# A change to a kernel

A Trainium2 kernel in Tile. Each change is traced through the code before it is run; then its result is given, and at the end why.

## The inputs

From the reference program:

~~~python
D_MODEL = 1024
BATCH = 1
SEQ = 1024
DEPTH = 1
GRID_W = 64
CTX_LEN = 256
N_HEADS = 8
N_KV_HEADS = 2
HEAD_DIM = 64
GQA_GROUP = N_HEADS // N_KV_HEADS
ATT_WIDTH = N_HEADS * HEAD_DIM
KV_WIDTH = N_KV_HEADS * HEAD_DIM
CONV_WIDTH = D_MODEL - ATT_WIDTH
CONV_GROUPS = 8
CONV_K = 3
WINDOW = 128
BLOCK = 128
ROPE_THETA = 10000.0
N_EXPERTS = 16
EC_CAPACITY_FACTOR = 2
D_EXPERT = 1024
EPS = 1e-6
IN_WIDTH = ATT_WIDTH + 2 * KV_WIDTH + 3 * CONV_WIDTH
SPLIT_POINTS = [ATT_WIDTH, ATT_WIDTH + KV_WIDTH, ATT_WIDTH + 2 * KV_WIDTH,
                ATT_WIDTH + 2 * KV_WIDTH + CONV_WIDTH, ATT_WIDTH + 2 * KV_WIDTH + 2 * CONV_WIDTH]
kernel_name = "hybrid_dit_swa_shortconv_ecmoe"
_drawn_inputs = setup_inputs
def setup_inputs(seed: int = 0) -> dict:
    key = jax.random.key(seed)
    ks = jax.random.split(key, 17)
    D = D_MODEL
    nrm = jax.random.normal
    f32 = jnp.float32
    return {
        "x": nrm(ks[0], (BATCH, SEQ, D), f32),
        "c": nrm(ks[1], (BATCH, D), f32),
        "ctx": nrm(ks[2], (BATCH, CTX_LEN, D), f32),
        "c_ctx": nrm(ks[3], (D,), f32),
        "w_ada": nrm(ks[4], (DEPTH, D, 6 * D), f32) * (0.5 * D ** -0.5),
        "b_ada": nrm(ks[5], (DEPTH, 6 * D), f32) * 0.01,
        "g_mix": 1.0 + 0.1 * nrm(ks[6], (DEPTH, D), f32),
        "w_in": nrm(ks[7], (DEPTH, D, IN_WIDTH), f32) * D ** -0.5,
        "conv_w": nrm(ks[8], (DEPTH, CONV_K, CONV_WIDTH), f32) * CONV_K ** -0.5,
        "sink": nrm(ks[9], (DEPTH, N_HEADS), f32),
        "w_out": nrm(ks[10], (DEPTH, D, D), f32) * D ** -0.5,
        "g_ffn": 1.0 + 0.1 * nrm(ks[11], (DEPTH, D), f32),
        "w_router": nrm(ks[12], (DEPTH, D, N_EXPERTS), f32) * D ** -0.5,
        "w_gate": nrm(ks[13], (DEPTH, N_EXPERTS, D, D_EXPERT), f32) * D ** -0.5,
        "w_up": nrm(ks[14], (DEPTH, N_EXPERTS, D, D_EXPERT), f32) * D ** -0.5,
        "w_down": nrm(ks[15], (DEPTH, N_EXPERTS, D_EXPERT, D), f32) * D_EXPERT ** -0.5,
        "g_final": 1.0 + 0.1 * nrm(ks[16], (D,), f32),
    }
def setup_inputs(seed=0):
    import zlib
    import numpy as np
    out = dict(_drawn_inputs(seed))
    spreads = {}
    factors = {'ctx': 3.72, 'b_ada': 4.745, 'sink': 8.0, 'g_ffn': 3.268}
    for name, (base, spread) in spreads.items():
        noise = np.random.default_rng([zlib.crc32(name.encode()), seed]).standard_normal(out[name].shape)
        drawn = base * np.exp(spread * noise) if base else spread * noise
        out[name] = __import__('jax').numpy.asarray(drawn.astype(out[name].dtype))
    for name, factor in factors.items():
        out[name] = (out[name] * factor).astype(out[name].dtype)
    return out
~~~

## The kernel

This version passes the check below. Parts that the changes do not touch are left out, as marked.

~~~python
import math
from contextlib import ExitStack
import numpy as np
import concourse.bass as bass
import concourse.tile as tile
from concourse import mybir
from concourse._compat import with_exitstack
F32 = mybir.dt.float32
F32R = mybir.dt.float32r
BF = mybir.dt.bfloat16
I32 = mybir.dt.int32
AF = mybir.ActivationFunctionType
OP = mybir.AluOpType
AX = mybir.AxisListType
ET = mybir.EngineType
D = 1024
S = 1024
CTX = 256
NH = 8
HD = 64
NE = 16
CAP = 128
EPS = 1e-6
NT = S // 128
KC = D // 128
QW = 512
BG0, CG0, HV0 = 768, 1280, 1792
NEG = -1.0e30
NSLOT = 21
NW4 = 3
class Slots:
    def __init__(self, pool, n):
        self.pool = pool
        self.free_list = list(range(n))
        self.count = 0
        self.names = {}
    def get(self, shape, dtype, name, slot=None):
        assert slot is not None or self.free_list, sorted(self.names.values())
        i = self.free_list.pop(0) if slot is None else slot
        self.count += 1
        self.names[i] = name
        t = self.pool.tile([128, 2048], dtype, tag=f"slot{i}", name=f"{name}_{self.count}")
        return shaped(t, shape), i
    def put(self, *slots):
        for s in slots:
            assert s not in self.free_list
            self.free_list.append(s)
            self.names.pop(s, None)
def shaped(t, shape):
    v = t[:, :math.prod(shape)]
    if len(shape) == 2:
        v = v.rearrange("p (a b) -> p a b", a=shape[0])
    elif len(shape) == 3:
        v = v.rearrange("p (a b c) -> p a b c", a=shape[0], b=shape[1])
    return v
def weave(streams):
    left = [[g, 0.0, total] for g, total in streams]
    while left:
        s = min(left, key=lambda q: q[1] / q[2])
        try:
            s[1] += next(s[0])
        except StopIteration:
            left.remove(s)
def steps(*gens):
    for g in gens:
        yield from g
@with_exitstack
def tile_layer(ctx, tc, x, c, cx, c_ctx, w_ada, b_ada, g_mix, w_in, conv_w, sink, w_out, g_ffn,
               w_router, w_gate, w_up, w_down, g_final, rope, amask, ident_in, triu_in, iota_in, out):
    nc = tc.nc
    consts = ctx.enter_context(tc.tile_pool(name="consts", bufs=1))
    big = ctx.enter_context(tc.tile_pool(name="big", bufs=1))
    work = ctx.enter_context(tc.tile_pool(name="work", bufs=1))
    psum = ctx.enter_context(tc.tile_pool(name="psum", bufs=1, space=bass.MemoryType.PSUM))
    dram = ctx.enter_context(tc.tile_pool(name="dram", bufs=1, space=bass.MemoryType.DRAM))
    ctx.enter_context(tc.manual_schedule(engines={ET.PE}))
    slots = Slots(big, NSLOT)
    x_t = x.rearrange("o (t p) d -> (o t) p d", p=128)
    cx_t = cx.rearrange("o (t p) d -> (o t) p d", p=128)
# ... lines 80 to 83 left out
    rows_d = dram.tile([4, D], F32, name="rows_d")
    h2_d = dram.tile([S, D], F32, name="h2_d")
    acc_d = dram.tile([S, D], F32, name="acc_d")
    def w4(name, shape=(1024,), dtype=F32, tag="w4"):
        return shaped(work.tile([128, 1026 if dtype != BF else 2052], dtype, tag=tag, bufs=NW4, name=name), shape)
    def wm(name, shape=(1024,), dtype=F32):
        return w4(name, shape, dtype, "wm")
    def p2(i, name):
        return psum.tile([128, 2, 512], F32, tag=f"P{i}", name=name)
    def p1(i, name):
        return psum.tile([128, 512], F32, tag=f"C{i}", name=name)
    flip = [0]
    def p1n(name, n=2):
        flip[0] = (flip[0] + 1) % n
        return p1(flip[0], name)
    mm = nc.tensor.matmul
    def load_pair(src, i, name):
        t, s = slots.get((2, D), F32, name)
        nc.sync.dma_start(t, src.rearrange("o (t p) d -> p (o t) d", p=128)[:, 2 * i:2 * i + 2, :])
        return t, s
    ctx_tiles = load_pair(cx, 0, "cxt")
    ident = consts.tile([128, 128], F32, name="ident")
    nc.sync.dma_start(ident, ident_in)
    small = consts.tile([128, 128], F32, name="small")
# ... lines 108 to 113 left out
    for k in range(KC):
        t, s = slots.get((2 * D,), F32, "wa")
        nc.sync.dma_start(t, wada_k[k][:, 0:2 * D])
        wa.append((t, s))
    wkv_r, s_wkvr = slots.get((8, 256), F32, "wkvr")
    nc.sync.dma_start(wkv_r, win_v[:, :, QW:768])
    xp = [load_pair(x, i, "xt") for i in range(2)]
    ropet = work.tile([128, NT, 3, 32], F32, tag="early", name="ropet")
    nc.sync.dma_start(ropet, rope)
    ssq = consts.tile([128, 16], F32, name="ssq")
    rstd = consts.tile([128, 16], F32, name="rstd")
    ntmp = consts.tile([128, 2, 16], F32, name="ntmp")
    ntmi = consts.tile([128, 16], I32, name="ntmi")
    ones_b = consts.tile([128, 128], BF, name="ones_b")
    nc.vector.memset(ones_b, 1.0)
    sel = consts.tile([128, 4, 4], F32, name="sel")
# ... lines 130 to 132 left out
    smallT = consts.tile([128, 52], F32, name="smallT")
# ... lines 134 to 138 left out
    silu_c = consts.tile([128, 16], F32, name="silu_c")
    nc.scalar.activation(silu_c, smallT[:, 0:16], AF.Silu)
    cst = consts.tile([128, 8, 4], F32R, name="cst")
    for j in range(2):
        sl = silu_c[:, 8 * j:8 * j + 8]
        nc.vector.tensor_copy(cst[:, :, 2 * j], sl)
        nc.vector.tensor_tensor(cst[:, :, 2 * j + 1], sl, cst[:, :, 2 * j].bitcast(F32), op=OP.subtract)
    def rms(t, col, junk):
        nc.scalar.activation(junk, t, AF.Square, accum_out=ssq[:, col:col + 1])
        h, a = [ntmp[:, i, col:col + 1] for i in range(2)]
        y = rstd[:, col:col + 1]
        nc.vector.tensor_scalar(h, ssq[:, col:col + 1], 0.5 / D, 0.5 * EPS, op0=OP.mult, op1=OP.add)
        nc.vector.tensor_scalar(ntmi[:, col:col + 1], h.bitcast(I32), 1, None, op0=OP.logical_shift_right)
        nc.vector.tensor_scalar(y.bitcast(I32), ntmi[:, col:col + 1], -1, 0x5f3759df - 0x400000 - 2 ** 31,
                                op0=OP.mult, op1=OP.add)
        for _ in range(3):
            nc.vector.tensor_scalar(a, y, y, h, op0=OP.mult, op1=OP.mult)
            nc.vector.tensor_scalar(y, a, 1.5, y, op0=OP.subtract, op1=OP.mult)
    def newton(c0, n):
        h, a, y = ntmp[:, 0, c0:c0 + n], ntmp[:, 1, c0:c0 + n], rstd[:, c0:c0 + n]
        nc.vector.tensor_scalar(h, ssq[:, c0:c0 + n], 0.5 / D, 0.5 * EPS, op0=OP.mult, op1=OP.add)
        nc.vector.tensor_scalar(ntmi[:, c0:c0 + n], h.bitcast(I32), 1, None, op0=OP.logical_shift_right)
        nc.vector.tensor_scalar(y.bitcast(I32), ntmi[:, c0:c0 + n], -1, 0x5f3759df - 0x400000 - 2 ** 31,
                                op0=OP.mult, op1=OP.add)
        for _ in range(3):
            nc.vector.tensor_tensor(a, y, y, op=OP.mult)
            nc.vector.tensor_tensor(a, a, h, op=OP.mult)
            nc.vector.scalar_tensor_tensor(y, a, 1.5, y, op0=OP.subtract, op1=OP.mult)
    def norm_tiles(pairs, c0):
        n = 2 * len(pairs)
        for i in range(n):
            nc.scalar.activation(w4("junk"), pairs[i // 2][0][:, i % 2], AF.Square, accum_out=ssq[:, c0 + i:c0 + i + 1])
        newton(c0, n)
        for i in range(n):
            t = pairs[i // 2][0][:, i % 2]
            nc.vector.tensor_scalar(t, t, rstd[:, c0 + i:c0 + i + 1], None, op0=OP.mult)
    def split(name, src, shape):
        hi, s1 = slots.get(shape, F32R, name + "h")
        lo, s2 = slots.get(shape, F32R, name + "l")
        nc.scalar.copy(hi, src)
        nc.vector.tensor_tensor(lo, src, hi.bitcast(F32), op=OP.subtract)
        return hi, lo, s1, s2
    pm = [p2(0, "pm0"), p2(1, "pm1")]
    for k in range(KC):
        t, s = wa[k]
        hi, lo, s1, s2 = split("wa", t, (2 * D,))
        for w, first, last in ((hi, k == 0, False), (lo, False, k == KC - 1)):
            for n in range(4):
                mm(pm[n // 2][:4, n % 2, :], cst[:, k, :], w[:, n * 512:(n + 1) * 512], start=first, stop=last)
        slots.put(s, s1, s2)
        if k == 2:
            norm_tiles([ctx_tiles], 8)
    norm_tiles(xp, 0)
    xp += [load_pair(x, 2 + i, "xt") for i in range(2)]
    mrow = slots.get((4, 512), F32, "mrow")
    for n in range(4):
        (nc.scalar.copy if n % 2 else nc.vector.tensor_copy)(mrow[0][:4, n], pm[n // 2][:4, n % 2, :])
    pmT = p1n("pmT")
    mflat = mrow[0].rearrange("p a b -> p (a b)")
    for j in range(16):
        nc.tensor.transpose(pmT[:, 4 * j:4 * j + 4], mflat[:4, j * 128:(j + 1) * 128], ident[:4, :4])
    slots.put(mrow[1])
    mparts = work.tile([128, 16, 2, 2], F32, tag="sa", name="mparts")
    nc.vector.tensor_copy(mparts.rearrange("p j a b -> p (j a b)"), pmT[:, :64])
    pmTv = work.tile([128, 16, 2], F32, tag="lgT", name="pmTv")
    nc.vector.tensor_tensor(pmTv, mparts[:, :, :, 0], mparts[:, :, :, 1], op=OP.add)
    mshift = consts.tile([128, 8, 2], F32, name="mshift")
    mscale = consts.tile([128, 8, 2], F32, name="mscale")
# ... lines 207 to 210 left out
    sinkb = consts.tile([128, NH], F32, name="sinkb")
    sink8 = consts.tile([128, NH], F32, name="sink8")
    nc.sync.dma_start(sinkb, sink.partition_broadcast(128).rearrange("p o h -> p (o h)"))
    nc.vector.tensor_scalar(sink8, sinkb, 8.0, None, op0=OP.mult)
    def hT_slots(n, name):
        return [slots.get((4, n), F32R, name + a) for a in ("h", "l", "h", "l")]
    def build_hT(tiles, j, hT, k, mem=None):
        n = 128 * len(tiles)
        ps = p1n("ps_xt", 3)
        for i, t in enumerate(tiles):
            nc.tensor.transpose(ps[:, i * 128:(i + 1) * 128], t[:, k * 128:(k + 1) * 128], ident)
        hf = mem[:, k % 4] if mem is not None else w4("hf", (n,), tag=("w4", "wm")[k % 2])
        hi, lo = hT[2 * (k // 4)][0][:, k % 4], hT[2 * (k // 4) + 1][0][:, k % 4]
        if k % 2:
            nc.scalar.activation(hf, ps[:, :n], AF.Identity, scale=mscale[:, k, j:j + 1], bias=mshift[:, k, j:j + 1])
            nc.vector.tensor_copy(hi, hf)
            nc.vector.tensor_tensor(lo, hf, hi.bitcast(F32), op=OP.subtract)
        else:
            nc.vector.tensor_scalar(hf, ps[:, :n], mscale[:, k, j:j + 1], mshift[:, k, j:j + 1],
                                    op0=OP.mult, op1=OP.add)
            nc.scalar.copy(hi, hf)
            nc.gpsimd.tensor_tensor(lo, hf, hi.bitcast(F32), op=OP.subtract)
    def hl(hT, k, tok):
        g, kk = divmod(k, 4)
        return hT[2 * g][0][:, kk, tok], hT[2 * g + 1][0][:, kk, tok]
    kcv, s_kc = slots.get((1536,), F32R, "kcv")
    KCx = kcv[:, 0:1024].rearrange("p (a b c) -> p a b c", a=2, b=2)
    VCx = kcv[:, 1024:1536].rearrange("p (a b) -> p a b", a=2)
    vx, s_vx = slots.get((8, 256), F32R, "vx")
    KX, s_kx = zip(*[slots.get((2, S), F32R, "kx") for _ in range(2)])
    wkv_h, wkv_l, skv1, skv2 = split("wkv", wkv_r, (8, 256))
    slots.put(s_wkvr)
    def proj_kv(hT, banks, k):
        for i in range(2 * len(banks)):
            hi, lo = hl(hT, k, slice(i * 128, (i + 1) * 128))
            ps = banks[i // 2][:, (i % 2) * 256:(i % 2) * 256 + 256]
            mm(ps, hi, wkv_h[:, k], start=k == 0 and i % 2 == 0, stop=False, skip_group_check=True)
            mm(ps, hi, wkv_l[:, k], start=False, stop=False, skip_group_check=True)
            mm(ps, lo, wkv_h[:, k], start=False, stop=k == KC - 1 and i % 2 == 1, skip_group_check=True)
    def rotary(v, t0, nt, n):
        t12 = w4("t12", (2, nt * n * HD))
        out1, t2 = t12[:, 0], t12[:, 1]
        for i in range(nt):
            m = slice(i * n * HD, (i + 1) * n * HD)
            tab = ropet[:, t0 + i:t0 + i + 1]
            nc.vector.tensor_tensor(out1[:, m].rearrange("p (h d) -> p h d", d=32), v[i].rearrange("p (h d) -> p h d", d=32),
                                    tab[:, :, 0].to_broadcast([128, 2 * n, 32]), op=OP.mult)
            nc.vector.tensor_tensor(t2[:, m].rearrange("p (h d) -> p h d", d=HD), v[i].rearrange("p (h d) -> p h d", d=HD),
                                    tab[:, 0, 1:3].rearrange("p a b -> p (a b)").unsqueeze(1).to_broadcast([128, n, HD]),
                                    op=OP.mult)
        o, t = [q.rearrange("p (h d) -> p h d", d=HD) for q in (out1, t2)]
        nc.vector.tensor_tensor(o[:, :, 0:32], o[:, :, 0:32], t[:, :, 32:64], op=OP.add)
        nc.vector.tensor_tensor(o[:, :, 32:64], o[:, :, 32:64], t[:, :, 0:32], op=OP.add)
        return out1
    def kv_post(bank, vdst, t0):
        v2 = bank.rearrange("p (t c) -> p t c", t=2)
        for i in range(2):
            vin = v2[:, i, 128:256].rearrange("p (a c) -> p a c", a=2)
            vd = vdst[:, i].rearrange("p (a b c) -> p a b c", a=2, b=2)
            nc.scalar.copy(vd[:, :, 0], vin)
            nc.vector.tensor_tensor(vd[:, :, 1], vin, vd[:, :, 0].bitcast(F32), op=OP.subtract)
        if t0 is None:
            k1 = w4("k1", (256,))
            nc.vector.tensor_copy(k1.rearrange("p (t c) -> p t c", t=2), v2[:, :, 0:128])
        else:
            k1 = rotary([v2[:, i, 0:128] for i in range(2)], t0, 2, 2)
        kp = w4("kp", (2, 4, 128), F32R)
        kin = k1.rearrange("p (a b) -> p a b", a=4)[:, :, None, :].to_broadcast([128, 4, 2, HD])
        hi, lo = [kp[:, a].rearrange("p a (b c) -> p a b c", b=2) for a in range(2)]
        nc.scalar.copy(hi, kin)
        nc.vector.tensor_tensor(lo, kin, hi.bitcast(F32), op=OP.subtract)
        return kp
    def kv_turn(kp, kdst):
        for a in range(2):
            pk = p1n("pk", 3)
            for kv in range(2):
                for i in range(2):
                    nc.tensor.transpose(pk[:, (2 * kv + i) * 128:(2 * kv + i + 1) * 128],
                                        kp[:, a, 2 * i + kv].bitcast(F32), ident)
            nc.scalar.copy(kdst[a], pk.rearrange("p (b c) -> p b c", b=2))
    def turn_later(half, kps):
        for i, kp in enumerate(kps):
            t = 4 * half + 2 * i
            kv_turn(kp, [KX[a][:, :, t * 128:(t + 2) * 128] for a in range(2)])
    LAG = 3
    hcT = hT_slots(256, "hcT")
    hT = [hT_slots(512, "hT")]
    bank0, bank1 = p2(0, "ps_kv0"), p2(1, "ps_kv1")
    banks = [[p1(3, "ps_ckv")]] + [[b[:, 0], b[:, 1]] for b in (bank0, bank1)]
    feeds = [([ctx_tiles[0][:, i] for i in range(2)], 1, hcT), ([xp[i // 2][0][:, i % 2] for i in range(4)], 0, hT[0])]
    wq = []
    def wq_split(i):
        g, j = divmod(i, 2)
        if j == 0:
            wq.append([slots.get((4, 512), F32R, "wq" + a) for a in "hl"])
        hi, lo, src = [v[:, 2 * j:2 * j + 2] for v in (wq[g][0][0], wq[g][1][0], wqr[g][0])]
        nc.scalar.copy(hi, src)
        nc.vector.tensor_tensor(lo, src, hi.bitcast(F32), op=OP.subtract)
        if j == 1:
            slots.put(wqr[g][1])
    wqr, kps = [], {}
    def kv_stream():
        for i in range(3 * KC + LAG):
            n, k = divmod(i, KC)
            if i == 2 * KC:
                slots.put(xp[0][1], xp[1][1])
                hfs, s_hfs = slots.get((4, 512), F32, "hfs")
            if n < 3:
                build_hT(*feeds[n], k, hfs if n == 2 else None)
            m, k = divmod(i - LAG, KC)
            if m >= 0:
                proj_kv(feeds[m][2], banks[m], k)
            yield 1.74 if n else 0.9
            if i == KC - 1:
                norm_tiles(xp[2:], 4)
            if i == KC + 1:
                slots.put(ctx_tiles[1])
            if i == KC + LAG:
                slots.put(*[s for _, s in hcT])
                kps[2] = kv_post(banks[0][0], VCx, None)
                hT.append(hT_slots(512, "hT"))
                feeds.append(([xp[2 + i // 2][0][:, i % 2] for i in range(4)], 0, hT[1]))
                for g in range(2):
                    r, s_ = slots.get((4, 512), F32, "wqr")
                    nc.sync.dma_start(r, win_v[:, 4 * g:4 * g + 4, 0:QW])
                    wqr.append((r, s_))
            if i == KC + LAG + 4:
                kv_turn(kps[2], [KCx[:, a] for a in range(2)])
            if i == 2 * KC + LAG:
                kps[0] = [kv_post(banks[1][i], vx[:, 2 * i:2 * i + 2], 2 * i) for i in range(2)]
            if i == 2 * KC + LAG + 6:
                turn_later(0, kps[0])
            if i == 2 * KC + 1:
                wq_split(0)
                wq_split(1)
            if i == 3 * KC:
                slots.put(xp[2][1], xp[3][1], s_hfs)
                wq_split(2)
                wq_split(3)
        slots.put(skv1, skv2)
        kps[1] = [kv_post(banks[2][i], vx[:, 4 + 2 * i:6 + 2 * i], 4 + 2 * i) for i in range(2)]
    maskt = work.tile([128, 768], BF, tag="mp", name="maskt")
    nc.sync.dma_start(maskt, amask)
    mrows = p2(0, "mrows")
    def mod_row(r, acc):
        for k in range(KC):
            wt = wm("wmod")
            nc.sync.dma_start(wt, wada_k[k][:, (2 + r) * D:(3 + r) * D])
            if r % 2:
                dst = wt if k else acc
                nc.scalar.activation(dst, wt, AF.Copy, scale=silu_c[:, k:k + 1])
                if k:
                    nc.gpsimd.tensor_tensor(acc, acc, wt, op=OP.add)
            elif k == 0:
                nc.vector.tensor_scalar(acc, wt, silu_c[:, 0:1], None, op0=OP.mult)
            else:
                nc.vector.scalar_tensor_tensor(acc, wt, silu_c[:, k:k + 1], acc, op0=OP.mult, op1=OP.add)
            yield 1
    def mod_stream():
        yield 18
        accs = []
        def sums(j):
            for r in (2 * j, 2 * j + 1):
                for n in range(2):
                    mm(mrows[:4, n], sel[:, r], accs[j][0][:, r % 2, n * 512:(n + 1) * 512], start=r == 0, stop=r == 3)
            slots.put(accs[j][1])
        for j in range(2):
            accs.append(slots.get((2, D), F32, "acc"))
            g = [mod_row(2 * j + i, accs[j][0][:, i]) for i in range(2)]
            for k in range(KC):
                for q in g:
                    yield next(q)
                if j == 1 and k == 2:
                    sums(0)
        bias = w4("bias")
        nc.sync.dma_start(bias[0:4], b_ada[:, 2 * D:6 * D].rearrange("o (r f) -> (o r) f", r=4))
        yield 3
        yield 3
        sums(1)
        nc.vector.tensor_tensor(bias[0:4], mrows[:4].rearrange("p a b -> p (a b)"), bias[0:4], op=OP.add)
        nc.sync.dma_start(rows_d, bias[0:4])
    qT = []
    qs_of = {}
    def q_proj(t):
        half, i = divmod(t, 4)
        ps = p2(1, "ps_q")[:, 0] if t % 2 else p1(3, "ps_q")
        for k in range(KC):
            hi, lo = hl(hT[half], k, slice(i * 128, (i + 1) * 128))
            g, kk = divmod(k, 4)
            mm(ps, hi, wq[g][0][0][:, kk], start=k == 0, stop=False)
            mm(ps, hi, wq[g][1][0][:, kk], start=False, stop=False)
            mm(ps, lo, wq[g][0][0][:, kk], start=False, stop=k == KC - 1)
            yield 0.65
        t1 = rotary([ps], t, 1, 8)
        qs = w4("qs", (8, 2, HD), F32R)
        tv = t1.rearrange("p (h d) -> p h d", d=HD)
        nc.scalar.copy(qs[:, :, 0, :], tv)
        nc.vector.tensor_tensor(qs[:, :, 1, :], tv, qs[:, :, 0, :].bitcast(F32), op=OP.subtract)
        qs_of[t] = qs
    def q_turn(t):
        if t % 2 == 0:
            qT.append(slots.get((2, 8, 128), F32R, "qT"))
        qs = qs_of.pop(t)
        for g in range(2):
            pq = p1n("pq", 3)
            for h in range(4):
                nc.tensor.transpose(pq[:, h * 128:(h + 1) * 128],
                                    qs[:, 4 * g + h].rearrange("p a b -> p (a b)").bitcast(F32), ident)
            nc.scalar.copy(qT[-1][0][:, t % 2, 4 * g:4 * g + 4].rearrange("p a b -> p (a b)"), pq)
    def q_stream():
        for t in range(NT):
            for i, c in enumerate(q_proj(t)):
                yield c
                if t and i == 5:
                    q_turn(t - 1)
                    yield 0.9
                if t == 0 and i == 7:
                    turn_later(1, kps[1])
                    yield 1.8
    weave([(steps(kv_stream(), q_stream()), 95.0), (mod_stream(), 64.0)])
    for r in wq:
        slots.put(r[0][1], r[1][1])
    attT = {}
    negm = consts.tile([128, NT, NH], F32, name="negm")
    mx = consts.tile([128, NT, NH], F32, name="mx")
    esum = consts.tile([128, NT, NH], F32, name="esum")
    rec = consts.tile([128, NT, NH], F32, name="rec")
    prob = {}
    def geometry(b):
        blocks = [t for t in (b - 1, b, b + 1) if 0 <= t < NT]
        return blocks, 128 * (2 + len(blocks))
    def scores(u):
        b, hp = divmod(u, 4)
        kv = hp // 2
        blocks, W = geometry(b)
        loc = slice(blocks[0] * 128, (blocks[-1] + 1) * 128)
        sm2, s_sm = slots.get((2, 640), F32, "sm")
        for i in range(2):
            h = 2 * hp + i
            ps = p2(0, "ps_s")
            st = qT[b // 2][0][:, b % 2, h]
            for a in range(2):
                mm(ps[:, 0, 256:512], st, KCx[:, a, kv, :], start=a == 0, stop=a == 1)
            for a in range(2):
                mm(ps[:, 1, 0:W - 256], st, KX[a][:, kv, loc], start=a == 0, stop=a == 1)
            sm = sm2[:, i, :W]
            src = ps.rearrange("p a b -> p (a b)")[:, 256:256 + W]
            dst = sm
            if b == 0:
                mk = maskt.rearrange("p (a b) -> p a b", a=2)[:, :, 0:256]
                dst, src = [v.rearrange("p (a b) -> p a b", a=2) for v in (sm, src)]
            else:
                mk = maskt[:, 0:W]
            nc.vector.tensor_tensor_reduce(dst, src, mk, op0=OP.add, op1=OP.max, scale=1.0,
                                           scalar=sink8[:, h:h + 1], accum_out=mx[:, b, h:h + 1])
            nc.vector.tensor_scalar(negm[:, b, h:h + 1], mx[:, b, h:h + 1], -0.125, None, op0=OP.mult)
            nc.scalar.activation(sm, sm, AF.Exp, bias=negm[:, b, h:h + 1], scale=0.125,
                                 accum_out=esum[:, b, h:h + 1])
            yield 0.55
# ... lines 470 to 480 left out
    def values(u):
# ... lines 482 to 488 left out
        def flush():
            pth, js = pending.pop(0)
            for n, j in enumerate(js):
                vt = (VCx[:, j] if j < 2 else vx[:, blocks[j - 2]])[:, kv * 128:(kv + 1) * 128]
                for a in range(2):
                    mm(po, vt, pth[:, a, n * 256:(n + 1) * 256], start=j == 0 and a == 0, stop=j == nb - 1 and a == 1)
            return 0.22 * len(js)
        for j0 in range(0, nb, 2):
            js = list(range(j0, min(j0 + 2, nb)))
            n = 256 * len(js)
            ptf[0] ^= 1
            pt = p1(2 + ptf[0], "pt")
            for q, j in enumerate(js):
                for i in range(2):
                    nc.tensor.transpose(pt[:, (2 * q + i) * 128:(2 * q + i + 1) * 128],
                                        sm2[:, i, j * 128:(j + 1) * 128], ident)
            pth = w4("pth", (2, 512), F32R)
            nc.scalar.copy(pth[:, 0, :n], pt[:, :n])
            nc.vector.tensor_tensor(pth[:, 1, :n], pt[:, :n], pth[:, 0, :n].bitcast(F32), op=OP.subtract)
            pending.append((pth, js))
            yield 0.22 * len(js)
            if len(pending) > 1:
                yield flush()
        slots.put(s_sm)
        while pending:
            yield flush()
        if b // 4 not in attT:
            attT[b // 4] = slots.get((4, 512), F32, "attT")
        up = work.tile([64, 2, 128], F32, tag="up", name="up")
        nc.scalar.copy(up.rearrange("p b c -> p (b c)"), po[64:128])
        pov = po.rearrange("p (b c) -> p b c", b=2)
        for par in range(2):
            dst = attT[b // 4][0][64 * par:64 * par + 64, hp, (b % 4) * 128:(b % 4 + 1) * 128]
            nc.vector.tensor_tensor(dst, pov[:64, par], up[:, par], op=OP.add)
        if b % 2 and hp == 3:
            slots.put(qT[b // 2][1])
    rt = {}
    def router_consts():
        triu = consts.tile([128, 128], BF, name="triu")
        nc.sync.dma_start(triu, triu_in)
        iota1 = consts.tile([128, 128], F32, name="iota1")
        nc.sync.dma_start(iota1, iota_in[:, 0:128])
        tokid = consts.tile([128, 1], F32, name="tokid")
        nc.sync.dma_start(tokid, iota_in[:, 128:129])
        wr = consts.tile([128, 8, NE], F32, name="wr")
        nc.sync.dma_start(wr, w_router.rearrange("o (k p) e -> p (o k) e", p=128))
        modT = work.tile([24, 128], F32, tag="sa", name="modT")
        for i, src in enumerate((rows_d[1], rows_d[2], g_ffn[0])):
            nc.sync.dma_start(modT[8 * i:8 * i + 8], src.rearrange("(k p) -> k p", p=128))
        yield
        pmod = p1(2, "pmod")
        nc.tensor.transpose(pmod[:, :24], modT, ident[:24, :24])
        b2T = consts.tile([128, KC], F32, name="b2T")
        s2T = consts.tile([128, KC], F32, name="s2T")
# ... lines 543 to 549 left out
        lbias = consts.tile([128, NE], F32, name="lbias")
# ... lines 551 to 553 left out
        rt.update(triu=triu, iota1=iota1, tokid=tokid, wr=wr, lbias=lbias)
    def attention():
        rc = router_consts()
        for u in range(4 * NT + 1):
            if u == 2:
                q_turn(NT - 1)
            if 20 <= u < 24:
                next(rc, None)
            gens = ([scores(u)] if u < 4 * NT else []) + ([values(u - 1)] if u else [])
            while gens:
                for g in list(gens):
                    try:
                        yield next(g)
                    except StopIteration:
                        gens.remove(g)
# ... lines 569 to 571 left out
    def conv_load(i):
        if i >= 12:
            return
        f, part = divmod(i, 3)
        raw = wm("wcr", (8, 128))
        c0 = conv_col[part] + f * 128
        nc.sync.dma_start(raw, win_v[:, :, c0:c0 + 128])
        wsp, s_w = slots.get((2, 8, 128), F32R, "wcs")
        nc.scalar.copy(wsp[:, 0], raw)
        nc.gpsimd.tensor_tensor(wsp[:, 1], raw, wsp[:, 0].bitcast(F32), op=OP.subtract)
        conv_w_of[i] = (wsp, s_w)
    def conv():
        st = {}
        conv_load(0)
        for i in range(12):
            f, part = divmod(i, 3)
            conv_load(i + 1)
            wsp, s_w = conv_w_of.pop(i)
            if part == 0:
                st["cg"] = wm("cg", (2, 512))
                st["u"] = wm("u", (S + 2,))
                nc.vector.memset(st["u"][:, 0:1], 0.0)
                nc.vector.memset(st["u"][:, S + 1:S + 2], 0.0)
            for half in range(2):
                ps = p1n("ps_cv")
                for k in range(KC):
                    hi, lo = hl(hT[half], k, slice(0, 512))
                    mm(ps, wsp[:, 0, k], hi, start=k == 0, stop=False)
                    mm(ps, wsp[:, 0, k], lo, start=False, stop=False)
                    mm(ps, wsp[:, 1, k], hi, start=False, stop=k == KC - 1)
                    yield 0.65
                tok = slice(half * 512, (half + 1) * 512)
                if part == 0:
                    nc.scalar.copy(st["cg"][:, half], ps)
                elif part == 1:
                    nc.vector.tensor_tensor(st["u"][:, 1 + half * 512:1 + (half + 1) * 512], ps, st["cg"][:, half],
                                            op=OP.mult)
                else:
                    if f // 2 not in cvT:
                        cvT[f // 2] = slots.get((2, S), F32, "cvT")
                    nc.vector.tensor_tensor(cvT[f // 2][0][:, f % 2, tok], ps, st["y"][:, tok], op=OP.mult)
            slots.put(s_w)
            if part == 1:
                y = st["cg"].rearrange("p a b -> p (a b)")
                u = st["u"]
                nc.gpsimd.tensor_scalar(y, u[:, 0:S], convT_w[:, f:f + 1], None, op0=OP.mult)
                for j in (1, 2):
                    nc.vector.scalar_tensor_tensor(y, u[:, j:j + S], convT_w[:, 4 * j + f:4 * j + f + 1], y,
                                                   op0=OP.mult, op1=OP.add)
                st["y"] = y
    def bcast_row(dst, src):
        nc.sync.dma_start(dst, src.partition_broadcast(128))
    crow = {}
    wo = {}
    ah_of = {}
    def wo_load(kk):
        r, s_r = slots.get((2, D), F32, "wor")
        nc.sync.dma_start(r, wout_v[:, 2 * kk:2 * kk + 2, :])
        nc.gpsimd.tensor_tensor(r, r, crow["gt1"][:, None, :].to_broadcast([128, 2, D]), op=OP.mult)
        wo[kk] = [r, s_r]
    def wo_split(kk):
        r, s_r = wo[kk]
        wo[kk] = split("wo", r, (2, D))
        slots.put(s_r)
    def attended(t, parts):
        half, i = divmod(t, 4)
        if t not in ah_of:
            ah_of[t] = slots.get((2, 8, 128), F32R, "ah")
        ah = ah_of[t][0]
        for k0, n in parts:
            if k0 == 0:
                src = attT[half][0][:, :, i * 128:(i + 1) * 128]
            else:
                src = cvT[(k0 - 4) // 2][0][:, k0 % 2:k0 % 2 + n, t * 128:(t + 1) * 128]
            nc.scalar.copy(ah[:, 0, k0:k0 + n], src)
            nc.gpsimd.tensor_tensor(ah[:, 1, k0:k0 + n], src, ah[:, 0, k0:k0 + n].bitcast(F32), op=OP.subtract)
    def prepare():
        slots.put(s_kc, s_vx, *s_kx)
        crow["a"], crow["sa"] = slots.get((2, D), F32, "rowsA")
        crow["gt1"] = crow["a"][:, 0]
        bcast_row(crow["gt1"], rows_d[0])
        wo_load(0)
        yield 4
        wo_split(0)
        attended(0, ((0, 4),))
        wo_load(1)
        yield 8
        wo_split(1)
        attended(0, ((4, 2),))
        yield 6
        wo_load(2)
        yield 4
    weave([(steps(attention(), prepare()), 124), (conv(), 12 * 10.4)])
    late = [slots.free_list.pop(0) for _ in range(len(slots.free_list))]
    slots.put(*[s for _, s in hT[0]])
    slots.free_list += late
    slots.put(*[s for _, s in hT[1]])
    wo_load(3)
    wo_split(2)
    attended(0, ((6, 2),))
    wo_split(3)
    rowsb, s_rows1 = crow["a"], crow["sa"]
    rowsc, s_rows2 = slots.get((2, D), F32, "rowsB")
    GT1, S2, B2, GT2 = rowsb[:, 0], rowsb[:, 1], rowsc[:, 0], rowsc[:, 1]
    bcast_row(B2, rows_d[1])
    bcast_row(S2, rows_d[2])
    bcast_row(GT2, rows_d[3])
    gf = wm("gf")
    bcast_row(gf, g_ffn[0])
    nc.vector.scalar_tensor_tensor(S2, S2, 1.0, gf, op0=OP.add, op1=OP.mult)
    triu, iota1, tokid, wr, lbias = [rt[k] for k in ('triu', 'iota1', 'tokid', 'wr', 'lbias')]
    aff = consts.tile([128, NT, 32], F32, name="aff")
    nc.vector.memset(aff, 0.0)
    vals = work.tile([128, NT, NE, 8], BF, tag="early", name="vals")
    nc.vector.memset(vals, 0.0)
    res = consts.tile([128, NE], F32, name="res")
    srt = {}
    L = consts.tile([NE, 2, 128], F32, name="L")
    nc.vector.memset(L[:, 0], -1.0)
    lcur = [0]
    h2_of, x2_of = {}, {}
    def project(t):
        if t not in ah_of:
            attended(t, ((0, 4), (4, 2), (6, 2)))
        ah, s_ah = ah_of.pop(t)
        xt = w4("xres")
        nc.sync.dma_start(xt, x_t[t])
        x2_of[t] = xt
        h2_of[t] = wm("h2")
        po = p2(t % 2, "po")
        def chunk(k, ns):
            hi, lo = ah[:, 0, k], ah[:, 1, k]
            wh, wl = wo[k // 2][0][:, k % 2], wo[k // 2][1][:, k % 2]
            for a, w, first, last in ((hi, wh, k == 0, False), (hi, wl, False, False), (lo, wh, False, k == KC - 1)):
                for n in ns:
                    mm(po[:, n], a, w[:, n * 512:(n + 1) * 512], start=first, stop=last)
        def residual(n):
            cols = slice(n * 512, (n + 1) * 512)
            nc.vector.tensor_tensor(xt[:, cols], po[:, n], xt[:, cols], op=OP.add)
        if t < NT - 1:
            for k in range(KC):
                chunk(k, (0, 1))
                yield
            slots.put(s_ah)
            with tc.high_priority():
                for n in range(2):
                    residual(n)
                rms(xt, t, h2_of[t])
        else:
            for k in range(KC):
                chunk(k, (0,))
                if k % 2:
                    yield
            with tc.high_priority():
                residual(0)
                nc.scalar.activation(h2_of[t][:, 0:512], xt[:, 0:512], AF.Square, accum_out=ssq[:, t:t + 1])
            for k in range(KC):
                chunk(k, (1,))
                if k % 2:
                    yield
            slots.put(s_ah)
            with tc.high_priority():
                residual(1)
                nc.scalar.activation(h2_of[t][:, 512:1024], xt[:, 512:1024], AF.Square, accum_out=ssq[:, 8:9])
# ... lines 736 to 739 left out
    def finish_h2(t):
        h2, xt = h2_of.pop(t), x2_of.pop(t)
        nc.scalar.activation(h2, xt, AF.Copy, scale=rstd[:, t:t + 1])
        nc.gpsimd.tensor_tensor(h2, h2, S2, op=OP.mult)
        nc.gpsimd.tensor_tensor(h2, h2, B2, op=OP.add)
        nc.sync.dma_start(h2_d[t * 128:(t + 1) * 128, :], h2)
    x2T_of, plT_of = {}, {}
    def turn_x2(t, g):
        if g == 0:
            x2T_of[t] = wm("x2T")
        ph = p1(2 + g, "ph")
        for k in range(4 * g, 4 * g + 4):
            nc.tensor.transpose(ph[:, (k % 4) * 128:(k % 4 + 1) * 128], x2_of[t][:, k * 128:(k + 1) * 128], ident)
        nc.scalar.copy(x2T_of[t][:, g * 512:(g + 1) * 512], ph)
    def logits(t, g):
        if g == 0:
            plT_of[t] = p1(0, "plT")
        for k in range(4 * g, 4 * g + 4):
            mm(plT_of[t][:NE, :128], wr[:, k, :], x2T_of[t][:, k * 128:(k + 1) * 128], start=k == 0, stop=k == KC - 1)
    def route(t):
        if t < NT - 1:
# ... lines 761 to 765 left out
            logits(t, 1)
        else:
            logits(t, 1)
        plT = plT_of[t]
        lgT = work.tile([NE, 128], F32, tag="lgT", name="lgT")
# ... lines 771 to 775 left out
        sc = work.tile([128, 4], F32, tag="sc", bufs=2, name="sc")
        a_t = aff[:, t, 0:NE]
        nc.vector.scalar_tensor_tensor(a_t, pl[:, :NE], rstd[:, t:t + 1], lbias, op0=OP.mult, op1=OP.add)
        nc.vector.tensor_reduce(sc[:, 1:2], a_t, axis=AX.X, op=OP.max, negate=True)
        nc.scalar.activation(a_t, a_t, AF.Exp, bias=sc[:, 1:2], accum_out=sc[:, 2:3])
        nc.vector.reciprocal(sc[:, 3:4], sc[:, 2:3])
# ... lines 782 to 784 left out
    def keep_values(t):
        v, a_t = vals[:, t], aff[:, t, 0:NE]
        nc.gpsimd.memset(v[:, :, 0], float(128 * t))
        nc.gpsimd.tensor_copy(v[:, :, 1], tokid[:, 0:1].to_broadcast([128, NE]))
        nc.gpsimd.tensor_copy(v[:, :, 2], a_t)
        nc.gpsimd.tensor_tensor(res, a_t, v[:, :, 2], op=OP.subtract)
        nc.gpsimd.tensor_copy(v[:, :, 3], res)
        nc.gpsimd.tensor_tensor(v[:, :, 4], res, v[:, :, 3], op=OP.subtract)
    def half_cleaners(cur, other, s):
        while s:
            a, b = [v.rearrange("p (n two s) -> p n two s", two=2, s=s) for v in (cur, other)]
            nc.vector.tensor_tensor(b[:, :, 0], a[:, :, 0], a[:, :, 1], op=OP.max)
            nc.vector.tensor_tensor(b[:, :, 1], a[:, :, 0], a[:, :, 1], op=OP.min)
            cur, other = other, cur
            s //= 2
        return cur
    def sort(t0, n):
        P = 32 * n
        pa = p1(1, "pa")
        nc.tensor.transpose(pa[:P, :128], aff[:, t0:t0 + n, :].rearrange("p a b -> p (a b)"), ident)
        a = work.tile([128, 128], F32, tag="sa", name="sa")
        nc.vector.tensor_scalar(a[:P, 0:64], pa[:P, 0:64], -1.0, None, op0=OP.mult)
        nc.vector.tensor_copy(a[:P, 64:128], pa[:P, 64:128])
        s = work.tile([128, 128], F32, tag="ss", bufs=2, name="ss")
# ... lines 809 to 818 left out
        for j in range(n):
            srt[t0 + j] = s[32 * j:32 * j + NE]
    def merge(t):
        xq = work.tile([NE, 128], F32, tag="xq", name="xq")
        if t < NT - 1:
            nc.scalar.copy(xq, srt[t])
        else:
            xq = srt[t]
        cur = L[:, lcur[0]]
# ... lines 828 to 830 left out
        if t == NT - 1:
            return
        half_cleaners(nxt, cur, 64)
        lcur[0] ^= 1
# ... lines 835 to 842 left out
    def after(load, ins):
        tc.add_manual_dep(load.ins, ins.ins.name,
                          mybir.DependencyInfo(mybir.DependencyClass.Sync, mybir.DependencyReason.DATA), reason="order")
    def pump(keep):
        got = []
        while todo and len(slots.free_list) > keep:
            m, e, kk = todo.pop(0)
            t, s = slots.get((2, D), F32, "raw")
            ld = (nc.sync.dma_start(t, wsrc[m][0, e, kk * 256:(kk + 1) * 256, :].rearrange("(k p) f -> p k f", p=128)))
            if gates.get((m, e, kk)):
                after(ld, gates[m, e, kk])
            got.append(ld)
            loaded[m, e, kk] = (t, s)
        return got
    pump(2)
    def merges(ts):
        for t in ts:
            merge(t)
        return
        yield
    batches = {3: (0, 3), 5: (3, 2), 6: (5, 1), 7: (6, 1)}
    for t in range(NT):
# ... lines 865 to 867 left out
        if t in batches:
            t0, n = batches[t]
            side += [sort(t0, n), merges(range(t0, t0 + n))]
        side = steps(*side)
# ... lines 872 to 901 left out
    thr = consts.tile([NE, 1], F32, name="thr")
# ... lines 903 to 905 left out
    M = consts.tile([128, NT, 2, NE], BF, name="M")
# ... lines 907 to 916 left out
    above = work.tile([128, NE], BF, tag="got", bufs=2, name="above")
# ... lines 918 to 920 left out
    pos = work.tile([128, NT, 2, NE], F32, tag="mp", name="pos")
    nc.vector.tensor_tensor(pos, pfv, M, op=OP.mult)
    nc.vector.tensor_tensor(pos[:, :, 0, :], pos[:, :, 0, :], pos[:, :, 1, :], op=OP.add)
    idx = consts.tile([128, NE], I32, name="idx")
    gate_w = consts.tile([128, NE], F32, name="gate_w")
    onehot = {}
    def choose_mask(e):
        oh = wm("oh", (1024,), BF).rearrange("p (a b) -> p a b", a=NT)
        if e < 3:
            nc.vector.tensor_tensor(oh, iota1[:, None, :].to_broadcast([128, NT, 128]),
                                    pos[:, :, 0, e].unsqueeze(2).to_broadcast([128, NT, 128]), op=OP.is_equal)
        else:
            for t in range(NT):
                nc.gpsimd.tensor_scalar(oh[:, t], iota1, pos[:, t, 0, e:e + 1], None, op0=OP.is_equal)
        onehot[e] = oh
    def choose(e):
        oh = onehot.pop(e)
        pi = p1(0, "pi")
        for t in range(NT):
            mm(pi[:, 0:8], oh[:, t], vals[:, t, e, :], start=t == 0, stop=t == NT - 1)
        with nc.allow_low_precision("whole numbers"):
            found = nc.vector.tensor_reduce(idx[:, e:e + 1], pi[:, 0:2], axis=AX.X, op=OP.add)
        nc.vector.tensor_reduce(gate_w[:, e:e + 1], pi[:, 2:5], axis=AX.X, op=OP.add)
        return found
    def transpose_split(src, name):
        s = xslots.pop(0)
        dst, _ = slots.get((2, 8, 128), F32R, name, slot=s)
        for g in range(2):
            ps = p1(g, name + "p")
            for k in range(4):
                nc.tensor.transpose(ps[:, k * 128:(k + 1) * 128], src[:, (4 * g + k) * 128:(4 * g + k + 1) * 128], ident)
            d = dst[:, 0, 4 * g:4 * g + 4].rearrange("p a b -> p (a b)")
            nc.scalar.copy(d, ps)
            nc.vector.tensor_tensor(dst[:, 1, 4 * g:4 * g + 4].rearrange("p a b -> p (a b)"), ps, d.bitcast(F32),
                                    op=OP.subtract)
        return dst, s
# ... lines 957 to 971 left out
    def expert_mm(m, e, a_hl, ps):
        for k in range(KC):
            if (m, e, k) not in whl:
                split_rows(m, e, k)
            w, pair = whl.pop((m, e, k))
            for a, j, first, last in ((0, 0, k == 0, False), (0, 1, False, False), (1, 0, False, k == KC - 1)):
                for n in range(2):
                    mm(ps[n], a_hl[:, a, k], w[:, j, n * 512:(n + 1) * 512], start=first, stop=last)
            wpairs.append(pair)
            if k % 2:
                yield
    st = {}
    xrow = {}
    def gather(e):
        xr = wm("xr")
        nc.gpsimd.indirect_dma_start(out=xr, out_offset=None, in_=h2_d[:, :],
                                     in_offset=bass.IndirectOffsetOnAxis(ap=idx[:, e:e + 1], axis=0))
        xrow[e] = xr
    def turn_x(e):
        st[e] = {"x": transpose_split(xrow.pop(e), "xT")}
    def turn_h(e):
        st[e]["hT"] = transpose_split(st[e].pop("h"), "hTt")
    def gate_part(e):
        pg = p2(0, "pg")
        yield from expert_mm("g", e, st[e]["x"][0], [pg[:, 0], pg[:, 1]])
        h = w4("hid")
        nc.scalar.activation(h, pg.rearrange("p a b -> p (a b)"), AF.Silu)
        st[e]["h"] = h
    def up_part(e):
        xT, s_x = st[e]["x"]
        pu = p2(1, "pu")
        yield from expert_mm("u", e, xT, [pu[:, 0], pu[:, 1]])
        xslots.append(s_x)
        h = st[e]["h"]
        nc.vector.tensor_tensor(h, h, pu.rearrange("p a b -> p (a b)"), op=OP.mult)
    py_of = {}
    def weighted(e, py):
        y = w4("yt")
        for n in range(2):
            cols = slice(n * 512, (n + 1) * 512)
            nc.vector.scalar_tensor_tensor(y[:, cols], py[n], gate_w[:, e:e + 1], GT2[:, cols],
                                           op0=OP.mult, op1=OP.mult)
        return y
    def down_part(e):
        hTt, s_h = st.pop(e)["hT"]
        py = [p1(2 + n, "py") for n in range(2)]
        yield from expert_mm("d", e, hTt, py)
        xslots.append(s_h)
        if e < NE - 1:
            y = weighted(e, py)
            nc.gpsimd.indirect_dma_start(out=acc_d[:, :],
                                         out_offset=bass.IndirectOffsetOnAxis(ap=idx[:, e:e + 1], axis=0),
                                         in_=y, in_offset=None, compute_op=OP.add)
        else:
            py_of[e] = py
    def run(gen, at=(), do=()):
        for i, _ in enumerate(gen):
            for a, d in zip(at, do):
                if a == i:
                    d()
# ... lines 1032 to 1046 left out
        def ahead():
            choose(e + 2)
            gather(e + 2)
            if e + 3 < NE:
                choose_mask(e + 3)
# ... lines 1052 to 1059 left out
    eps = consts.tile([128, 1], F32, name="eps")
# ... lines 1061 to 1064 left out
    def inverse(c0, n):
        cs = slice(c0, c0 + n)
        h, r, q = ntmp[:, 0, cs], ntmp[:, 1, cs], rstd[:, cs]
        nc.scalar.activation(r, ssq[:, cs], AF.Sqrt, scale=1.0 / D, bias=eps)
        nc.vector.tensor_scalar(h, ssq[:, cs], -0.5 / D, -0.5 * EPS, op0=OP.mult, op1=OP.add)
        nc.vector.reciprocal(r, r)
        nc.vector.tensor_tensor(q, r, r, op=OP.mult)
        nc.vector.tensor_tensor(q, q, h, op=OP.mult)
        nc.vector.scalar_tensor_tensor(q, q, 1.5, r, op0=OP.add, op1=OP.mult)
    accs = []
    def squares(i):
        for j in range(2):
            nc.scalar.activation(w4("junk"), accs[i][:, j], AF.Square, accum_out=ssq[:, 2 * i + j:2 * i + j + 1])
    def finish(i):
        acc = accs[i]
        for j in (1, 0):
            r = rstd[:, 2 * i + j:2 * i + j + 1]
            if j and i < 3:
                nc.scalar.activation(acc[:, j], acc[:, j], AF.Copy, scale=r)
                nc.gpsimd.tensor_tensor(acc[:, j], acc[:, j], gfin, op=OP.mult)
            else:
                nc.vector.scalar_tensor_tensor(acc[:, j], acc[:, j], r, gfin, op0=OP.mult, op1=OP.mult)
        nc.sync.dma_start(out_t[2 * i:2 * i + 2].rearrange("t p d -> p t d"), acc)
# ... lines 1088 to 1129 left out
_INS = ['x', 'c', 'ctx', 'c_ctx', 'w_ada', 'b_ada', 'g_mix', 'w_in', 'conv_w', 'sink', 'w_out', 'g_ffn',
        'w_router', 'w_gate', 'w_up', 'w_down', 'g_final']
_OUTS = [((1, 1024, 1024), 'float32')]
def kernel(**inputs):
# ... lines 1134 to 1140 left out
    for name, a in given:
        arrays[f"in_{name}_dram"] = a
        args.append(nc.dram_tensor(f"in_{name}_dram", a.shape, _mybir.dt.from_np(a.dtype), kind="ExternalInput").ap())
    for i, (shape, dtype) in enumerate(_OUTS):
        dt = _mybir.dt.from_np(np.dtype(dtype))
        args.append(nc.dram_tensor(f"out_{i}_dram", shape, dt, kind="ExternalOutput").ap())
# ... lines 1147 to 1152 left out
~~~

## The check

Each version is built for the chip and then run in the instruction-level simulator with its race detector on. The run must end, and the outputs must be finite and agree with the reference within bounds. A version can fail by a data race, a semaphore race, a deadlock, NaN or inf, wrong values, a read of memory that it has not written, or a refusal by the build. The simulator fills memory that was never written with NaN and refuses most reads of bytes that still belong to an earlier tile. Tile gives a tile its slot at its first write; tiles of one tag take their slots in the order in which the code first writes them, while other ready work may be reordered; a deadlock over slots is found when the kernel is built.

## Change 1, to the kernel above

~~~diff
--- before.py
+++ after.py
@@ -26,8 +26,8 @@
 QW = 512
 BG0, CG0, HV0 = 768, 1280, 1792
 NEG = -1.0e30
-NSLOT = 21
-NW4 = 3
+NSLOT = 22
+NW4 = 2
 class Slots:
     def __init__(self, pool, n):
         self.pool = pool
~~~

### Trace

1. The diff has one hunk with two constants.
 - `NSLOT` 21 → 22: `Slots` over pool `big` gets one more tag, `slot21`, of `[128, 2048]` 4-byte elements, which is 8192 bytes per partition.
 - `NW4` 3 → 2: `w4` and `wm` allocate with `bufs=NW4`, so tags `w4` and `wm` each drop from three slots to two. Each slot is 1026 fp32, or 2052 bf16, per partition (4104 bytes). No shape, PSUM bank or index changes.

2. Space. One slot adds 8192 bytes; two removed buffers free 2 × 4104 = 8208, before padding. The net is about zero, so no sum is needed.

3. `NSLOT`. `self.free_list = list(range(n))` gains index 21. `get` asserts only that the list is not empty, and one more entry cannot make that fail. The explicit `slot=s` path draws from `xslots`, whose filling lines are left out. Tags are created by name, so index 21 gets its own storage.

4. Tag `w4` in `kv_stream`: do two `kv_post` calls need three slots? At i = 19, `kps[0]` writes t12, kp0, t12', kp1. The t12' tile reuses t12's slot; kp1 must wait for kp0, which is freed by the transposes of `turn_later(0, kps[0])` at i = 25. Does anything on PE before those transposes need kp1 or a later `w4` tile? `build_hT` for n = 2 takes `hfs` as `mem`, and `proj_kv` reads `hT` and `wkv_h`. In `turn_later`, kp0's transposes come before kp1's, so kp0 frees its slot first. This closes.

5. `kps[2]`, i = 11 to 15: kp holds one slot, and `hf` at i = 12 and i = 14 uses the other in turn, needing only its own transposes and copies. `kps[1]` is like step 4: `turn_later(1, kps[1])` runs at t = 0, i = 7, before that tile's `rotary`. Both close.

6. `q_stream` alone: `rotary` writes t12 and then `qs = w4("qs", ...)`; qs is freed by `q_turn(t - 1)` at i = 5 of the next tile, before the next `rotary`. Two slots suffice, with none spare.

7. `mod_stream` also takes a `w4` tile: `bias = w4("bias")`. It is written by DMA, then read by the add after `sums(1)`, then by the DMA to `rows_d`. Between allocation and `sums(1)` stand two `yield 3`. Which q tiles fall between?
 - `kv_stream` costs 8 × 0.9 + 19 × 1.74 = 40.26. Tile t = 0 costs 5.2 + 1.8, ending at 47.26. Each later tile costs 8 × 0.65 + 0.9 = 6.1, so t = 4 ends at 71.66 and t = 5 at 77.76.
 - `mod_stream` yields 18 and then 32 ones, which makes 50. `weave` resumes it once the first stream exceeds 50/64 × 95 = 74.22. The first stream reaches 74.26 after i = 3 of t = 5, and bias is coded there.
 - The next resumptions come above 53/64 × 95 = 78.67 and 56/64 × 95 = 83.125. The latter codes `sums(1)`.

8. Slots of `w4` from there. qs4 holds one slot; bias takes the other, freed by t12 of t = 4. `q_turn(4)` (after 75.56) frees qs4. On resumption at 77.76, t12 of t = 5 takes that slot. Then qs5 needs a slot: one is t12, which is read by qs5's own writes `nc.scalar.copy(qs[:, :, 0, :], tv)` and the subtract; the other is bias.

9. Who frees bias? The add reading `mrows`, after the matmuls of `sums(1)`, and then the `rows_d` DMA. Does `sums(1)` precede `q_turn(5)` on PE? `q_turn(5)` is coded on resumption after i = 5 of t = 6, at 77.76 + 3.90 = 81.66, where 81.66/95 = 0.860 is below 56/64 = 0.875. So its transposes come first; `sums(1)` follows at 83.21. `manual_schedule(engines={ET.PE})` keeps PE in code order.

10. The cycle is: `q_turn(5)` waits for qs5; qs5 waits for bias's slot; bias waits for `sums(1)`; `sums(1)` stands behind `q_turn(5)` on PE. Could another first-write order avoid it? Tiles of one tag are first written in code order, and bias is coded before t12 of t = 5. With three slots qs5 had the third, so the old code was free of this cycle.

11. Remaining places. `wmod` on tag `wm` depends only on DMA and elementwise work. In `conv`, `cg` and `u` hold both `wm` slots while `conv_load` asks for `wcr`: at i = 0, `conv_load(1)` precedes `cg`, but `conv_load(2)` at i = 1 asks while both are held, and part 2 (i = 2) needs that weight before y, kept in `cg`, is read last. Tile `u` is free after the vector operations of part 1, so `wcr` can follow it. No second cycle is needed for the finding.

12. Forecast: the slot cycle of step 10 is fixed by code order and holds on every schedule. It should be found at build, before any simulated value exists.

Verdict before the run: it deadlocks (chance of passing: 3 in 100).

### Result

The version deadlocked.

~~~text
DeadlockException: Deadlock detected!
Tile vals_4078 (needed by I-4079, InstMemset from kernel.py::686) is waiting for a slot of tag 'early' of pool 'work' (bufs=1); all of that tag's slots are held by ropet_106.
Tile wor_120_4056 (needed by I-4057, InstDMACopy from kernel.py::629) is waiting for a slot of tag 'slot13' of pool 'big' (bufs=1); all of that tag's slots are held by hTh_42_325.
Tile raw_127_4085 (needed by I-4086, InstDMACopy from kernel.py::851) is waiting for a slot of tag 'slot15' of pool 'big' (bufs=1); all of that tag's slots are held by hTh_46_520.
Tile raw_128_4087 (needed by I-4088, InstDMACopy from kernel.py::851) is waiting for a slot of tag 'slot17' of pool 'big' (bufs=1); all of that tag's slots are held by hTl_47_521.
Tile raw_129_4089 (needed by I-4090, InstDMACopy from kernel.py::851) is waiting for a slot of tag 'slot9' of pool 'big' (bufs=1); all of that tag's slots are held by hTh_48_522.
Tile raw_130_4091 (needed by I-4092, InstDMACopy from kernel.py::851) is waiting for a slot of tag 'slot0' of pool 'big' (bufs=1); all of that tag's slots are held by hTl_49_523.
Tile wor_116_3953 (needed by I-3954, InstDMACopy from kernel.py::629) is waiting for a slot of tag 'slot19' of pool 'big' (bufs=1); all of that tag's slots are held by kx_34_315.
Tile qs_1313 (needed by I-1314, InstTensorCopy from kernel.py::407) is waiting for a slot of tag 'w4' of pool 'work' (bufs=2); all of that tag's slots are held by bias_1281, t12_1308.
Tile wcs_64_1428 (needed by I-1429, InstTensorCopy from kernel.py::580) is waiting for a slot of tag 'slot16' of pool 'big' (bufs=1); all of that tag's slots are held by acc_58_1042.
Tile u_1437 (needed by I-1438, InstMemset from kernel.py::593) is waiting for a slot of tag 'wm' of pool 'work' (bufs=2); all of that tag's slots are held by wcr_1426, wcr_1431.
[cut]
~~~

## Trying a fix

Step 10 found it: the cut message shows `qs_1313` waiting on `w4` (`bufs=2`), held by `bias_1281` and `t12_1308`. `NW4 = 2` set it off. A repair must take `bias` off `w4`; `wm` suits, its last `wmod` being coded earlier and `conv` later.

~~~diff
--- before.py
+++ after.py
@@ -383,5 +383,5 @@
                 if j == 1 and k == 2:
                     sums(0)
-        bias = w4("bias")
+        bias = wm("bias")
         nc.sync.dma_start(bias[0:4], b_ada[:, 2 * D:6 * D].rearrange("o (r f) -> (o r) f", r=4))
         yield 3
~~~

Tag `w4` then holds only `t12` and `qs` here, and `q_turn(t - 1)` frees the older `qs` before the next `rotary`. On `wm`, `bias` finishes before `conv_load(0)` is coded, and space is unchanged. In `conv`, `wcr` can wait for `u`; in `values`, the flush frees the older `pth`. The risk is a hidden second cycle: the left-out calls of `choose_mask`, `gather` and `turn_x` now share two `wm` slots. Chance of passing: 69 in 100.

The patched version passed the check.

The run confirms that moving `bias` to `wm` cures the fault for the check; the patched version was not run on a chip. `NSLOT = 22` and `NW4 = 2` both stay. The price is a possible wait: the second `wcr` can wait for `bias` to be released. "`bias` finishes before `conv_load(0)` is coded" is loose: its uses are coded before. "A repair must take `bias` off `w4`" is too strict: coding `sums(1)` before `q_turn(5)` would also break this cycle. The feared second cycle, a guess at left-out lines, did not appear. Not all of the calls it names are left out: `ahead` shows one of `gather` and one of `choose_mask`. And `turn_x` takes no `wm` tile; it reads the one that `gather` wrote.

## Why change 1 failed

The rule comes from the check's text and the message: a tile gets its slot at its first write, in code order within its tag, and waits while all of the tag's buffers are held. The wait becomes a deadlock when the release of every holder depends on the waiter: `t12` is released by the writes of `qs5` itself, and `bias` by `sums(1)` behind `q_turn(5)`. Before the change, a third buffer protected these lines. The PE link is not printed in the message; it rests on code order under `manual_schedule`.

On a chip. The build stops while the instructions are being ordered, so no program exists and nothing reaches a chip.

The trace in hindsight. The forecast before the first run was right; steps 7 to 10 decided it, and their numbers hold when recounted. Step 9 leans on its reading that `manual_schedule` keeps PE in code order, which no printed line spells out; the results fit it. Step 3 notes that the lines filling `xslots` are left out. Step 11 is wrong that `wmod` depends only on DMA and elementwise work: its products go to an `acc` tile, whose slot in `big` can first have to be released by earlier PE work. The finding does not rest on that sentence. The wait of `u_1437` behind two `wcr` tiles is not the cycle that step 11 examined. It was downstream: the patched version passes with two `wm` slots and `conv` untouched.

To carry over. When a shared tag loses a buffer, list the tiles live together, also across interleaved generators, and check whether the release of every holder depends on the tile that now waits, directly or through an engine whose order is fixed.
